# Marker DMAs on the sync queue: layout of the `marks` buffer and its completion waits

A Trainium2 kernel in Tile, reviewed for correctness before it was run.

## The reference

~~~python
import numpy as np
def setup_inputs():
    batch, seq_len, in_dim, out_dim = 16, 2048, 256, 256
    rank = 16
    return {
        "x": np.random.randn(batch, seq_len, in_dim).astype(np.float32),
        "W": np.random.randn(in_dim, out_dim).astype(np.float32) * 0.02,
        "lora_A": np.random.randn(in_dim, rank).astype(np.float32) * 0.02,
        "lora_B": np.random.randn(rank, out_dim).astype(np.float32) * 0.02,
        "m": np.abs(np.random.randn(out_dim).astype(np.float32)) + 0.1,
        "scale": np.float32(1.0),
    }
def reference(x: np.ndarray, W: np.ndarray, lora_A: np.ndarray, lora_B: np.ndarray,
              m: np.ndarray, scale: float) -> np.ndarray:
    batch, seq_len, in_dim = x.shape
    out_dim = W.shape[1]
    W_adapted = W + scale * (lora_A @ lora_B)
    W_norm = np.sqrt(np.sum(W_adapted ** 2, axis=0, keepdims=True) + 1e-8)
    W_normalized = W_adapted / W_norm
    W_final = W_normalized * m
    x_flat = x.reshape(-1, in_dim)
    y = x_flat @ W_final
    return y.reshape(batch, seq_len, out_dim).astype(np.float32)
import numpy as _np_drawn
_drawn = setup_inputs
def setup_inputs():
    _np_drawn.random.seed(185791344)
    return _drawn()
~~~

## The kernel before

This version passed the check below.

~~~python
from contextlib import ExitStack
import concourse.bass as bass
import concourse.tile as tile
from concourse import bass_utils, mybir
from concourse.masks import make_identity
from concourse._compat import with_exitstack
@with_exitstack
def kernel_body(
    ctx: ExitStack,
    tc: tile.TileContext,
    x: bass.AP,
    W: bass.AP,
    lora_A: bass.AP,
    lora_B: bass.AP,
    m: bass.AP,
    scale: float,
    out: bass.AP,
):
    nc = tc.nc
    P = 128
    FP32 = mybir.dt.float32
    BF16 = mybir.dt.bfloat16
    AF = mybir.ActivationFunctionType
    ALU = mybir.AluOpType
    x_flat = x.flatten_outer_dims()
    out_flat = out.flatten_outer_dims()
    N, IN = x_flat.shape
    OUT = W.shape[1]
    R = lora_A.shape[1]
    KC = IN // P
    J = 4
    DJ = 32
    BLK = DJ * P
    NBLK = N // BLK
    assert IN == OUT and IN % P == 0 and OUT % P == 0 and N % BLK == 0
    XBUFS = 5
    CH = DJ // J
    NCH = NBLK * CH
    NPR = NCH // 2
    PRB = CH // 2
    NXB = 2
    NXT = 2
    F8 = 2 * J * P
    PE = mybir.EngineType.PE
    critical = ExitStack()
    critical.enter_context(tc.tile_critical())
    def sb(name, shape, dtype):
        return ctx.enter_context(nc.sbuf_tensor(name, shape, dtype))
    def ps(name, shape, dtype):
        return ctx.enter_context(nc.psum_tensor(name, shape, dtype))
    x_bufs = [sb(f"x_sb{k}", [P, DJ, IN], FP32) for k in range(XBUFS)]
    xb_bufs = [sb(f"xb{k}", [P, 2 * J, IN], BF16) for k in range(NXB)]
    xt_bufs = [sb(f"xt{k}", [P, F8, KC], BF16) for k in range(NXT)]
    w_nat = sb("w_nat", [P, KC, OUT], FP32)
    a_nat = sb("a_nat", [P, KC, R], FP32)
    b_nat = sb("b_nat", [R, OUT], FP32)
    m_row = sb("m_row", [1, OUT], FP32)
    identity = sb("identity", [P, P], FP32)
    zeros = sb("zeros", [P, P], FP32)
    ones = sb("ones", [P, P], FP32)
    eps_col = sb("eps_col", [P, 1], FP32)
    warm = sb("warm", [P, 1], FP32)
    b_bf = sb("b_bf", [R, OUT], BF16)
    aT = sb("aT", [R, KC * P], BF16)
    wa = sb("wa", [P, KC, OUT], FP32)
    sq = sb("sq", [P, KC, OUT], FP32)
    wam = sb("wam", [P, KC, OUT], FP32)
    norm = sb("norm", [P, OUT], FP32)
    rnorm = sb("rnorm", [P, OUT], FP32)
    m_all = sb("m_all", [P, OUT], FP32)
    marks = sb("marks", [16, 32], FP32)
    w_final = sb("w_final", [P, KC, OUT], BF16)
    xt_ps = [ps(f"xt_ps{k}", [P, F8], FP32) for k in range(2)]
    y_ps = [ps(f"y_ps{k}", [P, J, OUT], FP32) for k in range(2)]
    aT_ps = y_ps[0][0:R, 0, :]
    ab_ps = y_ps[0][:, 2:4, :]
    n2_ps = y_ps[1][:, 0, :]
    mb_ps = y_ps[1][:, 2, :]
    late = [nc.alloc_semaphore(f"store{b}") for b in range(NBLK - XBUFS, NBLK + 1)]
    sems = {f"store{NBLK - XBUFS + k}": s for k, s in enumerate(late)}
    def sem(name):
        if name not in sems:
            sems[name] = tc.alloc_semaphore(name)
        return sems[name]
    parts = [(b * CH, CH) for b in range(NBLK - 1)]
    parts += [(NCH - CH, CH // 2), (NCH - CH // 2, CH // 2)]
    part_of = {}
    for n, (g0, cnt) in enumerate(parts):
        for g in range(g0, g0 + cnt):
            part_of[g] = n
    def in_sbuf(g0, cnt):
        b, c = divmod(g0, CH)
        return x_bufs[b % XBUFS][:, c * J : (c + cnt) * J, :]
    def in_dram(dram, g0, cnt):
        return dram[g0 * J * P : (g0 + cnt) * J * P].rearrange("(p j) k -> p j k", p=P)
    def load_x(n):
        nc.sync.dma_start(
            out=in_sbuf(*parts[n]), in_=in_dram(x_flat, *parts[n])
        ).then_inc(sem(f"load{n}"), 16)
    def store_y(n):
        nc.scalar.dma_start(
            out=in_dram(out_flat, *parts[n]), in_=in_sbuf(*parts[n])
        ).then_inc(sem(f"store{n}"), 16)
    nc.scalar.dma_start(
        out=a_nat[:], in_=lora_A.rearrange("(p t) r -> p t r", t=KC)
    ).then_inc(sem("load_a"), 16)
    nc.scalar.dma_start(
        out=w_nat[:], in_=W.rearrange("(p t) o -> p t o", t=KC)
    ).then_inc(sem("load_w"), 16)
    nc.scalar.dma_start(out=b_nat[:], in_=lora_B).then_inc(sem("load_b"), 16)
    nc.scalar.dma_start(out=m_row[:], in_=m[None, :]).then_inc(sem("load_m"), 16)
    for n in range(len(parts)):
        b = parts[n][0] // CH
        if b == XBUFS and parts[n][0] % CH == 0:
            for k in range(1, 17):
                nc.sync.dma_start(
                    out=marks[0:k, 0 : 16 + k], in_=lora_B[0:k, 0 : 16 + k]
                ).then_inc(sem("marks"), 16)
                nc.sync.wait_ge(sem("marks"), 16 * k)
        if b >= XBUFS and parts[n][0] % CH == 0:
            nc.sync.wait_ge(sem(f"store{b - XBUFS}"), 16)
        load_x(n)
    nc.gpsimd.memset(zeros[:], 0.0).then_inc(sem("pool"), 1)
    nc.gpsimd.wait_ge(sem("pool"), 1)
    nc.gpsimd.affine_select(
        out=identity[:],
        in_=zeros[:],
        compare_op=ALU.not_equal,
        fill=1.0,
        base=0,
        pattern=[[-1, P]],
        channel_multiplier=1,
    ).then_inc(sem("ident"), 1)
    for p in range(NPR):
        b, c = divmod(p, PRB)
        if p == 0 or part_of[2 * p - 1] != part_of[2 * p]:
            nc.gpsimd.wait_ge(sem(f"load{part_of[2 * p]}"), 16)
        if p >= NXB:
            nc.gpsimd.wait_ge(sem("turned"), p - NXB + 1)
        nc.gpsimd.tensor_copy(
            out=xb_bufs[p % NXB][:],
            in_=x_bufs[b % XBUFS][:, 2 * c * J : 2 * (c + 1) * J, :],
        ).then_inc(sem("rounded"), 1)
    nc.gpsimd.wait_ge(sem("turned"), NPR - NXB + 1)
    nc.gpsimd.memset(xb_bufs[NPR % NXB][:], 0.0).then_inc(sem("rounded"), 1)
    dv = sem("dve")
    nc.vector.memset(ones[:], 1.0)
    nc.vector.memset(eps_col[:], 1e-8).then_inc(dv, 1)
    nc.vector.wait_ge(sem("load_b"), 16)
    nc.vector.tensor_copy(out=b_bf[:], in_=b_nat[:])
    nc.vector.wait_ge(sem("pe"), 1)
    nc.vector.tensor_copy(out=aT[:], in_=aT_ps).then_inc(dv, 1)
    nc.vector.wait_ge(sem("load_w"), 16)
    nc.vector.wait_ge(sem("pe"), 2)
    nc.vector.scalar_tensor_tensor(
        out=wa[:], in0=ab_ps, scalar=float(scale), in1=w_nat[:], op0=ALU.mult, op1=ALU.add
    ).then_inc(dv, 1)
    nc.vector.wait_ge(dv, 3)
    nc.vector.tensor_mul(out=sq[:], in0=wa[:], in1=wa[:]).then_inc(dv, 1)
    nc.vector.wait_ge(sem("pe"), 4)
    nc.vector.tensor_copy(out=m_all[:], in_=mb_ps).then_inc(dv, 1)
    nc.vector.wait_ge(dv, 5)
    for t in range(KC):
        i = nc.vector.tensor_mul(out=wam[:, t], in0=wa[:, t], in1=m_all[:])
    i.then_inc(dv, 1)
    nc.vector.wait_ge(sem("act"), 1)
    nc.vector.reciprocal(out=rnorm[:], in_=norm[:]).then_inc(dv, 1)
    nc.vector.wait_ge(dv, 7)
    for t in range(KC):
        i = nc.vector.tensor_mul(out=w_final[:, t], in0=wam[:, t], in1=rnorm[:])
    i.then_inc(dv, 1)
    for p in range(NPR):
        nc.vector.wait_ge(sem("turned"), p + 1)
        nc.vector.tensor_copy(
            out=xt_bufs[p % NXT][:].rearrange("p r t -> p (r t)").bitcast(FP32),
            in_=xt_ps[p % 2][:],
        ).then_inc(sem("copied"), 1)
    nc.scalar.wait_ge(dv, 1)
    nc.scalar.activation(out=warm[:], in_=eps_col[:], func=AF.Sqrt)
    nc.scalar.wait_ge(sem("pe"), 3)
    nc.scalar.activation(
        out=norm[:], in_=n2_ps, func=AF.Sqrt, bias=eps_col[:]
    ).then_inc(sem("act"), 1)
    for g in range(NCH):
        b, c = divmod(g, CH)
        nc.scalar.wait_ge(sem("product"), g + 1)
        nc.scalar.copy(
            out=x_bufs[b % XBUFS][:, c * J : (c + 1) * J, :], in_=y_ps[g % 2][:]
        ).then_inc(sem("room"), 1)
        n = part_of[g]
        if g == NCH - 1 or part_of[g + 1] != n:
            nc.scalar.drain().then_inc(sem("done"), 1)
            nc.scalar.wait_ge(sem("done"), n + 1)
            store_y(n)
    pe = sem("pe")
    nc.tensor.wait_ge(sem("ident"), 1)
    nc.tensor.wait_ge(sem("load_a"), 16)
    for t in range(KC):
        i = nc.tensor.transpose(aT_ps[:, t * P : (t + 1) * P], a_nat[:, t, :], identity[:])
    i.then_inc(pe, 1)
    nc.tensor.wait_ge(dv, 2)
    for t in range(KC):
        i = nc.tensor.matmul(
            ab_ps[:, t, :], aT[:, t * P : (t + 1) * P], b_bf[:], start=True, stop=True
        )
    i.then_inc(pe, 1)
    nc.tensor.wait_ge(dv, 4)
    for t in range(KC):
        i = nc.tensor.matmul(
            n2_ps, ones[:], sq[:, t, :], start=(t == 0), stop=(t == KC - 1)
        )
    i.then_inc(pe, 1)
    nc.tensor.wait_ge(sem("load_m"), 16)
    nc.tensor.matmul(mb_ps, ones[0:1, :], m_row[:], start=True, stop=True).then_inc(pe, 1)
    nc.tensor.wait_ge(dv, 8)
    nc.tensor.sem_inc(sem("room"), 2)
    def take(name):
        nc.tensor.sem_inc(sem(name), -1).wait_op(sem(name), 1, "sem-ge")
    j_order = []
    for a in range(J // 2):
        j_order.append(a)
        j_order.append(a + J // 2)
    def turned(p):
        take("rounded")
        for j in range(2 * J):
            i = nc.tensor.transpose(
                xt_ps[p % 2][:, j * P : (j + 1) * P],
                xb_bufs[p % NXB][:, j, :].bitcast(FP32),
                identity[:],
            )
        i.then_inc(sem("turned"), 1)
    def product(p):
        take("copied")
        for h in range(2):
            take("room")
            for t in range(KC):
                for j in j_order:
                    r = (h * J + j) * P
                    i = nc.tensor.matmul(
                        y_ps[h][:, j, :],
                        xt_bufs[p % NXT][:, r : r + P, t],
                        w_final[:, t, :],
                        start=(t == 0 and (j % (J // 2)) == 0),
                        stop=(t == KC - 1 and (j % (J // 2)) == (J // 2) - 1),
                    )
            i.then_inc(sem("product"), 1)
    turned(0)
    with nc.Fori(0, NPR // 2, 1, engines=[PE], head_slot={PE: 128}):
        turned(1)
        product(0)
        product(1)
        turned(0)
    critical.close()
    tc.close()
    tc.compile()
    for s in late:
        nc.sync.wait_ge(s, 16)
        nc.sync.sem_clear(s)
_INS = ['x', 'W', 'lora_A', 'lora_B', 'm', 'scale']
_OUTS = [((16, 2048, 256), 'float32')]
_NUMBERS = {'scale': 1.0}
def kernel(**inputs):
    import numpy as _np
    import concourse.bacc as _bacc
    import concourse.tile as _tile
    from concourse import mybir as _mybir
    from concourse.bass_utils import run_bass_kernel_spmd as _run
    nc = _bacc.Bacc("TRN2", target_bir_lowering=False, num_devices=1)
    arrays, args = {}, []
    for name in _INS:
        if name in _NUMBERS:
            args.append(_NUMBERS[name])
            continue
        a = _np.ascontiguousarray(inputs[name])
        if a.dtype.kind in "iu":
            a = a.astype(_np.int64)
        arrays[f"in_{name}_dram"] = a
        args.append(nc.dram_tensor(f"in_{name}_dram", a.shape, _mybir.dt.from_np(a.dtype), kind="ExternalInput").ap())
    for i, (shape, dtype) in enumerate(_OUTS):
        dt = _mybir.dt.from_np(_np.dtype(dtype))
        args.append(nc.dram_tensor(f"out_{i}_dram", shape, dt, kind="ExternalOutput").ap())
    with _tile.TileContext(nc) as tc:
        kernel_body(tc, *args)
    r = _run(nc, [arrays], core_ids=[0])
    got = tuple(r.results[0][f"out_{i}_dram"] for i in range(len(_OUTS)))
    return got[0]
~~~

## The change

The sixteen small marker transfers that the sync engine issues before the sixth block's load no longer run one after another. Each transfer gets its own slot in a larger `marks` tile, so all sixteen may be in flight together. The sync engine therefore reaches the wait for the first store, and the loads after it, without sixteen DMA round trips. A single wait after the last load collects all the markers before the kernel ends.

~~~diff
--- before.py
+++ after.py
@@ -67,9 +67,9 @@
     wam = sb("wam", [P, KC, OUT], FP32)
     norm = sb("norm", [P, OUT], FP32)
     rnorm = sb("rnorm", [P, OUT], FP32)
     m_all = sb("m_all", [P, OUT], FP32)
-    marks = sb("marks", [16, 32], FP32)
+    marks = sb("marks", [16, 17, 32], FP32)
     w_final = sb("w_final", [P, KC, OUT], BF16)
     xt_ps = [ps(f"xt_ps{k}", [P, F8], FP32) for k in range(2)]
     y_ps = [ps(f"y_ps{k}", [P, J, OUT], FP32) for k in range(2)]
     aT_ps = y_ps[0][0:R, 0, :]
@@ -113,14 +113,14 @@
         b = parts[n][0] // CH
         if b == XBUFS and parts[n][0] % CH == 0:
             for k in range(1, 17):
                 nc.sync.dma_start(
-                    out=marks[0:k, 0 : 16 + k], in_=lora_B[0:k, 0 : 16 + k]
+                    out=marks[0:k, k, 0 : 16 + k], in_=lora_B[0:k, 0 : 16 + k]
                 ).then_inc(sem("marks"), 16)
-                nc.sync.wait_ge(sem("marks"), 16 * k)
         if b >= XBUFS and parts[n][0] % CH == 0:
             nc.sync.wait_ge(sem(f"store{b - XBUFS}"), 16)
         load_x(n)
+    nc.sync.wait_ge(sem("marks"), 256)
     nc.gpsimd.memset(zeros[:], 0.0).then_inc(sem("pool"), 1)
     nc.gpsimd.wait_ge(sem("pool"), 1)
     nc.gpsimd.affine_select(
         out=identity[:],
~~~

## The check

The check is the build for the chip, then a run in the instruction-level simulator with its race detector on. The run must end, and the outputs must be finite and agree with the reference within bounds. The ways it can end:

A. it passes
B. a data race: two accesses to the same memory (SBUF, PSUM or DRAM) that nothing orders, a PSUM bank conflict among them
C. a semaphore race: a wait that different increments can meet, or an increment or clear that is not ordered with a wait and can change what the wait sees
D. deadlock or hang: instructions wait on each other for ever, whether the build finds the cycle, the simulator stops, or the run times out
E. NaN or inf turns up in an output or on the way
F. wrong values: finite, but they differ from the reference by more than the check allows
G. a read of memory that was never written or still holds another tile's data, or an access out of bounds
H. the build refuses the kernel: no space, an operand or instruction that the hardware rules do not allow, or a check of the builder such as low-precision accumulation
I. the chip stops the program with an error

## The review, before the run

The compute path is untouched. The risk lies in the `marks` tile, its semaphore and the order of the sync queue.

**Overlapping writes to `marks`.** Formerly every transfer wrote `marks[0:k, 0 : 16 + k]`, so the destinations overlapped and the wait inside the loop kept them apart. That wait is gone.
- The new destination is `marks[0:k, k, 0 : 16 + k]` in a `[16, 17, 32]` tile.
- Slot k covers bytes 128k to 128k + 4(16 + k) of a partition. The largest run is 32 floats, or 128 bytes, so it ends where the next slot starts.
- No two transfers share a byte, even if each is taken as one interval per partition. No order between them is needed.

**Bounds and shapes.** k runs from 1 to 16, the middle dimension is 17, the partitions reach 16 and the columns reach 32. The source `lora_B[0:k, 0 : 16 + k]` lies inside `[16, 256]`. The integer index drops a dimension, so both sides are `[k, 16 + k]`. Slot 0 is never written, but nothing reads `marks`. `lora_B` is only read, also by the load of `b_nat`.

**The semaphore `marks` (least trusted place).** Sixteen transfers in flight now share one semaphore. The Trainium skill's DMA page warns that a partial count on a shared semaphore does not say which transfer landed.
- No partial wait is left. The increments total 16 × 16 = 256, and the only wait is `nc.sync.wait_ge(sem("marks"), 256)`.
- Only the full set of increments can meet that wait, so no different subset can release it.
- 256 was already the last value waited for in the old loop, so no new range of values is used.
- The guard `b == XBUFS and parts[n][0] % CH == 0` holds once, for n = 5, so the markers are issued once. The second half of the split last block (n = 8) has b = 7 and fails it.
- The wait precedes `critical.close()` and `tc.close()`, so a later release or clear of the semaphore follows all sixteen increments.

**Order lost elsewhere.** The old waits also delayed load 5. Its real guard remains: `nc.sync.wait_ge(sem(f"store{b - XBUFS}"), 16)` waits for store 0 before `x_bufs[0]` is overwritten. Loads 6 and 7 wait for stores 1 and 2. Part 8 fills the other half of block 7's buffer and follows the store 2 wait in program order. The GpSimd read of the old block precedes its store through `rounded`, `turned`, `copied` and `product`. None of that chain used `marks`.

**Deadlock.** The markers depend on nothing but their issue. The final wait comes after every load has been issued, so no compute engine can be starved by it. The waits on `late` stores 3 to 8 follow in sync program order and do not feed back.

**Space.** In bytes per partition, the x buffers take 5 × 32768 = 163840. The `xb` and `xt` pairs take 8192 each, and the rest took about 17.2 KB. That was about 197.4 KB, and `marks` grows from 128 to 2176 bytes, giving about 199.5 KB. The SBUF page's usable figure of about 208 KiB is 212992 bytes, which leaves about 13 KB. The earlier version already exceeded 192 KiB (196608 bytes), so that smaller limit is not in force.

**Build rules.** The marker DMAs are fp32 to fp32 with a contiguous last dimension and element-aligned starts, and partitions come from dim 0. Each has few descriptors, far below the limit per engine. The PE stream and its `head_slot={PE: 128}` loop are unchanged.

**PSUM and numerics.** Banks, accumulation flags, bf16 rounding and the fp32-view transposes are as in the version that passed. `marks` feeds no output.

The one remaining doubt is a race detector that objects to several outstanding DMAs on one semaphore even when the only wait is for the total.

Chances: A 94%, B 1%, C 2%, D 1%, E 0.3%, F 0.4%, G 0.3%, H 0.8%, I 0.2%.

Forecast: A

## The result

The version passed the check. It also gave the right result on a Trainium2 chip.

## An earlier try

An earlier version of this change failed with a data race:

~~~text
RaceCondition: Single-core race (core 0)
WRITE(marks) without proper synchronization with prior op WRITE(marks) that updates marks to 16, but this WRITE only waited on marks >= 0. Both are SDMA packets (numbered per (queue, engine) ring, over the whole run, in the order their producers registered them): prior is packets on HWDGE queue of SP (qSPDynamicHW) engines 0 (#5 on engine 0); current is packets on HWDGE queue of SP (qSPDynamicHW) engines 0,1 (#6 on engine 0): same ring (engine 0), but no packet from #5 up to (not including) #6 carries DMB or WB, and a bit on the later packet itself orders nothing before it. Remedy: DMB or WB o [cut]
Prior Instruction I-66 :  SP DMACopy out=[dt.float32@marks_set:[[32, 1], [1, 17]]] in=[dt.float32@in_lora_B_dram_set:[[1, 1], [1, 17]]] queue=qSPDynamicHW mode=Copy oob_is_err=True cce_op=AluOpType.bypass single_packet=False ant_dge_precooked=True  update:S[marks]+=16
Current Instruction I-67 :  SP DMACopy out=[dt.float32@marks_set:[[32, 2], [1, 18]]] in=[dt.float32@in_lora_B_dram_set:[[256, 2], [1, 18]]] queue=qSPDynamicHW mode=Copy oob_is_err=True cce_op=AluOpType.bypass single_packet=False ant_dge_precooked=True  update:S[marks]+=16
~~~

From that version to this one:

~~~diff
--- before.py
+++ after.py
@@ -68,7 +68,7 @@
     norm = sb("norm", [P, OUT], FP32)
     rnorm = sb("rnorm", [P, OUT], FP32)
     m_all = sb("m_all", [P, OUT], FP32)
-    marks = sb("marks", [16, 32], FP32)
+    marks = sb("marks", [16, 17, 32], FP32)
     w_final = sb("w_final", [P, KC, OUT], BF16)
     xt_ps = [ps(f"xt_ps{k}", [P, F8], FP32) for k in range(2)]
     y_ps = [ps(f"y_ps{k}", [P, J, OUT], FP32) for k in range(2)]
@@ -114,7 +114,7 @@
         if b == XBUFS and parts[n][0] % CH == 0:
             for k in range(1, 17):
                 nc.sync.dma_start(
-                    out=marks[0:k, 0 : 16 + k], in_=lora_B[0:k, 0 : 16 + k]
+                    out=marks[0:k, k, 0 : 16 + k], in_=lora_B[0:k, 0 : 16 + k]
                 ).then_inc(sem("marks"), 16)
         if b >= XBUFS and parts[n][0] % CH == 0:
             nc.sync.wait_ge(sem(f"store{b - XBUFS}"), 16)
~~~

## Which parts matter

Each of these was run through the same check:

- the change without its part at lines 71 to 71 (from `marks = sb("marks", [16, 32], FP32)`) of the kernel before: was refused by the build ("IndexError: too many indices for AP: access pattern is 2-dimensional, but 3 were indexed /   line 283, in kernel: kernel_body(tc, *args) /   line 117, in kernel_body: out=marks[0:k, k, 0 : 16 + k], in_=lora_B[0:k, 0 : 16 + k]")
- the change without its part at lines 117 to 119 (from `out=marks[0:k, 0 : 16 + k], in_=lora_B[0:k, 0 : 16 + k]`) of the kernel before: was refused by the build ("AssertionError: in_.size() = 17, out.size() = 544 in_.shape = (1, 17), out.shape = (1, 17, 32) /   line 284, in kernel: kernel_body(tc, *args) /   line 116, in kernel_body: nc.sync.dma_start(")
- the change without its part at lines 123 to 123 (from `nc.gpsimd.memset(zeros[:], 0.0).then_inc(sem("pool"), 1)`) of the kernel before: failed with a semaphore race ("SemaphoreRace: Pool (I-542) clears semaphore 115:marks from 256 to 0 but is not ordered after these increments of it, which may then land after it: /   SP (I-66) (incremented it to 16) /   SP (I-67) (incremented it to 32)")

## Why

**The marker destinations.** In the old layout, consecutive markers wrote the same bytes. k = 1 wrote partition 0, columns 0 to 16, and k = 2 wrote partitions 0 and 1, columns 0 to 17. The per-trip wait `nc.sync.wait_ge(sem("marks"), 16 * k)` kept them apart.

The earlier try had no such wait and kept `marks[0:k, 0 : 16 + k]`. The race detector stopped at exactly that pair: I-66 has the k = 1 shape, `[[32, 1], [1, 17]]`, and I-67 the k = 2 shape, `[[32, 2], [1, 18]]`. The message adds that both used `same ring (engine 0)` with no barrier bit between them. Issue from one queue was therefore not accepted as order. The Trainium skill's page "DMA: Bandwidth & Descriptors" agrees: descriptors start in order, but a later one may finish its write first.

This version removes the need for order. `out=marks[0:k, k, 0 : 16 + k]` puts marker k at float 32k of each partition. Its longest run is 32 floats at k = 16, so no run reaches the next slot. The diff from the earlier try changes only the tile shape and this index, so those two together closed the data race. A slot narrower than 32 floats would make the k = 16 run longer than its slot. A middle dimension of 16 would leave no slot for k = 16. Both are not run.

**The two layout edits depend on each other.** With the old tile and the new index, the build answers `access pattern is 2-dimensional, but 3 were indexed`. With the new tile and the old lines, which bring the per-trip wait back too, it answers `in_.size() = 17, out.size() = 544`, where 544 is 17 × 32. These runs show only that the edits belong together; neither reached the race detector.

**The final wait.** Nothing reads `marks`, so `nc.sync.wait_ge(sem("marks"), 256)` might look idle. The run without it failed with a semaphore race: Pool clears `115:marks from 256 to 0 but is not ordered after these increments of it`. The value was already 256 at the clear, so the increments had landed in that run. What was missing was an order that holds in every run; the message says the increments `may then land after it`.

Sixteen transfers of 16 make 256, and the guard admits only n = 5, so the wait is met exactly when all have completed. The Pool clear is not in the kernel source. The runs show that the SP wait suffices to order it, but the link from SP to Pool is not printed. A target of 240 or less would leave some increments unordered with the clear (not run). A higher target could never be met (not run).

**One semaphore for sixteen transfers.** Sharing is risky when a partial count is taken to mean that one transfer has finished. The only wait left is for the total, and the check accepted it.

**The x buffers.** The markers no longer hold load 5 back. Its guard is still `nc.sync.wait_ge(sem(f"store{b - XBUFS}"), 16)`, which was not changed. The passing run confirms that the marker waits were not needed for the reuse of `x_bufs`.

**Not settled.** No timing is shown, so whether the change gains speed is open. Whether the final wait could stand earlier, before the last loads, is not run.

## On a chip

The version gave the right result on a Trainium2 chip, but `marks` feeds no output, so by the code that result says nothing of the marker bytes themselves. That a full count of 256 means every marker has landed rests on the Trainium skill's DMA page, which says that only the full increment of a transfer signals all its data.

## The review in hindsight

The forecast was right, and two steps decided it. The first is "No two transfers share a byte, even if each is taken as one interval per partition", worked out from 128-byte slots and a longest run of 128 bytes. The earlier try failed at the overlap that this step rules out.

The second is "The wait precedes `critical.close()` and `tc.close()`, so a later release or clear of the semaphore follows all sixteen increments." The run without that wait failed on such a clear, so the review gave the wait its true purpose although nothing reads `marks`.

One small gap: this second step argues from program order on the sync engine. The clear is issued by Pool, so a cross-engine link is needed as well, and the review did not name one. The passing run shows that the link exists.

The remaining doubt, that several outstanding DMAs on one semaphore might be refused even with a wait for the total, is closed by the pass.

## What to carry to other kernels

When waits between DMAs on one queue are removed, compare their destinations byte by byte. The queue and the ring do not order two writes, so overlapping destinations are a race even if nobody reads them. Disjoint slots remove that overlap; whatever else the removed waits ordered, such as a read of the same bytes or the reuse of a buffer, must be checked separately. Then look for what happens to the semaphore at the end: even transfers whose data is never used need their full total ordered before the semaphore is cleared, here by a wait, and a clear on another engine must be ordered after that too. If several transfers in flight share that semaphore, check each wait on it for a value below the sum of their increments, because a partial count does not tell which transfer has landed.
